# A change to a kernel

A Trainium2 kernel in Tile for eight cores. Each change is traced through the code before it is run; then its result is given, and at the end why.

## The inputs

From the reference program:

~~~python
D_MODEL = 1024
BATCH = 1
SEQ = 256
DEPTH = 2
HEAD_DIM = 64
D_MIX = D_MODEL
N_HEADS_TOTAL = D_MIX // HEAD_DIM
N_HEADS_DIL = N_HEADS_TOTAL // 2
N_LRU_BLOCKS = N_HEADS_TOTAL // 4
N_HEADS_SB = N_HEADS_TOTAL // 4
W_DIL = N_HEADS_DIL * HEAD_DIM
W_LRU = N_LRU_BLOCKS * HEAD_DIM
W_SB = N_HEADS_SB * HEAD_DIM
D_IN = 4 * W_DIL + 2 * W_LRU + 4 * W_SB
ROPE_DIM = HEAD_DIM // 4
ROPE_THETA = 500000.0
DILATED_PATTERNS = ((128, 1), (512, 4), (2048, 16))
CONV_WIDTH = 4
LRU_C = 8.0
Q_BLOCK = 128
EPS = 1e-6
kernel_name = 'hybrid_dilated_rglru_stickbreaking'
_drawn_inputs = setup_float32
def setup_float32(seed: int = 0) -> dict:
    key = jax.random.key(0)
    ks = jax.random.split(key, 13)
    f32 = jnp.float32
    x = jax.random.normal(ks[0], (BATCH, SEQ, D_MODEL), f32)
    norm_gain = 1.0 + 0.02 * jax.random.normal(ks[1], (DEPTH, D_MODEL), f32)
    w_in = jax.random.normal(ks[2], (DEPTH, D_MODEL, D_IN), f32) * D_MODEL ** -0.5
    conv_w = jax.random.normal(ks[3], (DEPTH, CONV_WIDTH, W_LRU), f32) * CONV_WIDTH ** -0.5
    conv_b = 0.01 * jax.random.normal(ks[4], (DEPTH, W_LRU), f32)
    gate_a_w = jax.random.normal(ks[5], (DEPTH, N_LRU_BLOCKS, HEAD_DIM, HEAD_DIM), f32) * HEAD_DIM ** -0.5
    gate_a_b = 0.01 * jax.random.normal(ks[6], (DEPTH, N_LRU_BLOCKS, HEAD_DIM), f32)
    gate_x_w = jax.random.normal(ks[7], (DEPTH, N_LRU_BLOCKS, HEAD_DIM, HEAD_DIM), f32) * HEAD_DIM ** -0.5
    gate_x_b = 0.01 * jax.random.normal(ks[8], (DEPTH, N_LRU_BLOCKS, HEAD_DIM), f32)
    u = jax.random.uniform(ks[9], (DEPTH, W_LRU), f32, minval=0.9, maxval=0.999)
    a0 = u ** (1.0 / LRU_C)
    lru_lambda = jnp.log(a0) - jnp.log1p(-a0)
    w_out = jax.random.normal(ks[10], (DEPTH, D_MIX, D_MODEL), f32) * D_MIX ** -0.5
    final_gain = 1.0 + 0.02 * jax.random.normal(ks[11], (D_MODEL,), f32)
    return {'x': x, 'norm_gain': norm_gain, 'w_in': w_in, 'conv_w': conv_w, 'conv_b': conv_b,
            'gate_a_w': gate_a_w, 'gate_a_b': gate_a_b, 'gate_x_w': gate_x_w, 'gate_x_b': gate_x_b,
            'lru_lambda': lru_lambda, 'w_out': w_out, 'final_gain': final_gain}
def setup_float32(seed=0):
    import zlib
    import numpy as np
    out = dict(_drawn_inputs(seed))
    spreads = {}
    factors = {'norm_gain': 4.688,
     'conv_b': 3.54,
     'gate_a_b': 29.979,
     'gate_x_b': 26.581,
     'final_gain': 8.008}
    for name, (base, spread) in spreads.items():
        noise = np.random.default_rng([zlib.crc32(name.encode()), seed]).standard_normal(out[name].shape)
        drawn = base * np.exp(spread * noise) if base else spread * noise
        out[name] = __import__('jax').numpy.asarray(drawn.astype(out[name].dtype))
    for name, factor in factors.items():
        out[name] = (out[name] * factor).astype(out[name].dtype)
    return out
def setup_inputs():
    return {k: jnp.asarray(v).astype(jnp.bfloat16) for k, v in setup_float32(0).items()}
~~~

## The kernel

This version passes the check below. Lines that stand in the diff are not repeated here, as marked.

~~~python
import numpy as np
import ml_dtypes
from concourse import mybir
import concourse.bass as bass
BF = mybir.dt.bfloat16
F32 = mybir.dt.float32
HF = mybir.dt.float16
# ... lines 8 to 13 stand in the diff
A0, B0, L0, G0, V0, NC = 0, 128, 256, 384, 512, 608
CORES = ("core_a", "core_b", "hbm")
PAIR = ("core_a", "core_b")
GROUPS = [list(range(8))]
def input_shard_spec():
    return {
        "w_out": (None, None, CORES),
        "conv_w": (None, None, PAIR),
        "conv_b": (None, PAIR),
        "gate_a_w": (None, PAIR, None, "hbm"),
        "gate_a_b": (None, PAIR, "hbm"),
        "gate_x_w": (None, PAIR, None, "hbm"),
        "gate_x_b": (None, PAIR, "hbm"),
        "lru_lambda": (None, CORES),
        "final_gain": (CORES,),
    }
def _tables():
    bf = ml_dtypes.bfloat16
    q = np.arange(128)[:, None]
    k = np.arange(128)[None, :]
    def logc(delta):
        c = ((delta >= 0) & (delta <= 128)).astype(np.float64)
# ... lines 36 to 47 stand in the diff
    s = 8.0 ** -0.5
    c16 = np.concatenate([np.cos(ang), np.cos(ang)], 0) * s
    s16 = np.concatenate([-np.sin(ang), np.sin(ang)], 0) * s
    rope = np.concatenate([c16, s16], 0).astype(np.float32)
    sel = np.zeros((8, 64, 32))
    for r in range(8):
        for j in range(32):
            sel[r, (r % 2) * 32 + j, j] = 1.0
    return cb, rope, sel.astype(bf)
def flat(ap):
    return ap.rearrange("p a b -> p (a b)")
def kernel(tc, ins, outs):
    nc = tc.nc
    out = outs[0]
    x_d, w_d, wo_d = ins["x"], ins["w_in"], ins["w_out"]
    cb_np, rope_np, sel_np = _tables()
    cb_d = nc.inline_tensor(cb_np, name="cb")
    rope_d = nc.inline_tensor(rope_np, name="rope")
# ... lines 66 to 145 stand in the diff
        epst = tl([128, 1], F32, "epst")
        V.memset(epst[:], EPS)
        xl = [tl([65, 259], HF, f"xl{l}") for l in range(2)]
        wc = [tl([65, 4, 96], BF, f"wc{l}") for l in range(2)]
        for l in range(2):
            V.memset(w[l][:, :, L0 + 80:L0 + 96], 0.0)
            V.memset(w[l][:, :, L0 + 112:L0 + 128], 0.0)
# ... lines 153 to 192 stand in the diff
            for j in range(4):
                V.tensor_scalar(wc[l][0:64, j, :], gw[:, l, :], cwf[:, l, j:j + 1], None, ALU.mult)
            bp = pt([1, 96], "m")
# ... lines 196 to 210 stand in the diff
        sqo = tl([128, 256], BF, "sqo")
        ssp = tl([128, 2], F32, "ssp")
        ssall = tl([128, 8, 2], F32, "ssall")
        hown = tl([128, 256], BF, "hown")
# ... lines 215 to 382 stand in the diff
                finall = tl([128, 8, 130], F32, "finall")
                fss = fin[:, 128:130]
# ... lines 385 to 394 stand in the diff
                with tc.collective(replica_groups=GROUPS, shared_outs=[finall[:]], sems=1) as cc:
                    inc = cc.remote_dma_broadcast_einops(finall[:], fin[:], remote_sem=cc.sems[0], repeat="R p f -> S p R f")
                    cc.wait_inc(cc.sems[0], inc, acquire=[finall[:]])
                fr = tl([128, 2], F32, "fr")
                V.tensor_reduce(fr[:], finall[:, :, 128:130].rearrange("p r t -> p t r"), AX.X, ALU.add)
                S.activation(fr[:], fr[:], AF.Ln, scale=1.0 / 1024, bias=epst[:])
                S.activation(fr[:], fr[:], AF.Exp, scale=-0.5)
                ot = tl([128, 2, 1024], BF, "ot")
                for t in range(2):
                    V.tensor_scalar(ot[:, t, :].rearrange("p (r c) -> p r c", r=8), finall[:, :, t * 64:(t + 1) * 64].bitcast(BF), fr[:, t:t + 1], None, ALU.mult)
                    eng = nc.sync if t == 0 else nc.scalar
                    eng.dma_start(out=out[0, t * 128:(t + 1) * 128, :], in_=ot[:, t, :])
~~~

## The check

Each version is built for the chip and then run in the instruction-level simulator with its race detector on. The run must end, and the outputs must be finite and agree with the reference within bounds. A version can fail by a data race, a semaphore race, a deadlock, NaN or inf, wrong values, a read of memory that it has not written, or a refusal by the build. The simulator fills memory that was never written with NaN and refuses most reads of bytes that still belong to an earlier tile. Tile gives a tile its slot at its first write; tiles of one tag take their slots in the order in which the code first writes them, while other ready work may be reordered; a deadlock over slots is found when the kernel is built.

## Change 1, to the kernel above

~~~diff
--- before.py
+++ after.py
@@ -8,6 +8,7 @@
 AF = mybir.ActivationFunctionType
 ALU = mybir.AluOpType
 AX = mybir.AxisListType
+ET = mybir.EngineType
 NEG = -30000.0
 EPS = 1e-6
 BIG = 1e19
@@ -36,12 +37,8 @@
         c += (delta >= 0) & (delta % 4 == 0)
         c += (delta >= 0) & (delta % 16 == 0)
         v = np.where(c > 0, np.log(np.maximum(c, 1)), NEG)
-        hi = v.astype(bf)
-        lo = np.where(c > 0, v - hi.astype(np.float64), 0.0).astype(bf)
-        return hi, lo
-    h0, l0 = logc(q - k)
-    h1, l1 = logc(128 + q - k)
-    cb = np.stack([h0, h1, h0, l0, l1, l0], axis=1).astype(bf)
+        return v
+    cb = np.stack([logc(q - k), logc(128 + q - k), logc(q - k)], axis=1).astype(np.float16)
     pos = np.arange(256, dtype=np.float64)
     inv = 500000.0 ** (-np.arange(0, 16, 2, dtype=np.float64) / 16)
     ang = inv[:, None] * pos[None, :]
@@ -66,80 +63,92 @@
     sel_d = nc.inline_tensor(sel_np, name="sel")
     V, S, P, T = nc.vector, nc.scalar, nc.gpsimd, nc.tensor
     with tc.sbuf_pool(name="sb", bufs=1) as sb, tc.psum_pool(name="ps", bufs=1) as ps, \
-            nc.allow_non_contiguous_dma(reason="small parameter loads"):
+            nc.allow_non_contiguous_dma(reason="small parameter loads"), \
+            tc.manual_schedule(engines={ET.PE, ET.Activation, ET.DVE, ET.SP}):
         def tl(shape, dt, name):
             return sb.tile(shape, dt, name=name)
         def pt(shape, tag, dt=F32):
             return ps.tile(shape, dt, tag=tag, name=tag)
         xn = tl([128, 2, 1024], BF, "xn")
-        for t in range(2):
-            nc.sync.dma_start(out=xn[:, t, :], in_=x_d[0, t * 128:(t + 1) * 128, :])
-        pid = nc.sync.partition_id()
-        pair = pid >> 1
         ng = tl([8, 128], BF, "ng")
         gw = tl([64, 2, 96], BF, "gw")
         gbr = tl([1, 2, 64], BF, "gbr")
         cw = tl([64, 2, 4], BF, "cw")
         cvb = tl([64, 2], BF, "cvb")
         lam = tl([32, 2], BF, "lam")
-        q_ = nc.scalar
-        q_.dma_start(out=ng[:], in_=ins["norm_gain"][0, :].rearrange("(k p) -> k p", p=128))
-        q_.dma_start(out=lam[:], in_=ins["lru_lambda"][:, :].rearrange("l c -> c l"))
-        q_.dma_start(out=cw[:], in_=ins["conv_w"][:, :, :].rearrange("l w c -> c l w"))
-        q_.dma_start(out=gw[:, :, 0:32], in_=ins["gate_a_w"][:, 0, :, :].rearrange("l i o -> i l o"))
-        q_.dma_start(out=gw[:, :, 32:64], in_=ins["gate_x_w"][:, 0, :, :].rearrange("l i o -> i l o"))
+        for t in range(2):
+            nc.scalar.dma_start(out=xn[:, t, :], in_=x_d[0, t * 128:(t + 1) * 128, :])
         S.preload_act_table_set("natural_log_exp_and_others")
+        nc.scalar.dma_start(out=gw[:, :, 0:32], in_=ins["gate_a_w"][:, 0, :, :].rearrange("l i o -> i l o"))
+        nc.scalar.dma_start(out=gw[:, :, 32:64], in_=ins["gate_x_w"][:, 0, :, :].rearrange("l i o -> i l o"))
+        nc.sync.dma_start(out=ng[:], in_=ins["norm_gain"][0, :].rearrange("(k p) -> k p", p=128))
+        pid = nc.sync.partition_id()
+        pair = pid >> 1
         w = [tl([128, 8, NC], BF, f"w{l}") for l in range(2)]
         wo = [tl([128, 8, 128], BF, f"wo{l}") for l in range(2)]
         def wload(l, c0, n, src):
             nc.sync.dma_start(
                 out=w[l][:, :, c0:c0 + n],
                 in_=w_d[l].rearrange("(k p) e -> p k e", p=128)[:, :, bass.ds(src, n)])
-        xs_nat = tl([128, 2, 128], BF, "xs_nat")
-        hgb = tl([128, 1], BF, "hgb")
-        for l in range(2):
+        def wload_first(l):
             wload(l, L0, 64, pair * 64 + 2048)
+            wload(l, G0, 64, pid * 64 + 1536)
+            wload(l, G0 + 64, 32, pid * 32 + 2304)
+            wload(l, G0 + 96, 32, pid * 32 + 3328)
+        def wload_q(l):
             wload(l, A0, 64, pid * 64)
             wload(l, A0 + 64, 64, pair * 64 + 2560)
+        def wload_kv(l):
             wload(l, B0, 64, pid * 64 + 512)
-            if l == 0:
-                nc.sync.dma_start(out=gw[:, 0, 64:96], in_=sel_d[bass.ds(pid, 1), :, :].rearrange("a i o -> i (a o)"))
             wload(l, B0 + 64, 64, pair * 64 + 2816)
             wload(l, V0 + 64, 32, pid * 32 + 3072)
             wload(l, V0, 64, pid * 64 + 1024)
-            wload(l, G0 + 64, 32, pid * 32 + 2304)
-            wload(l, G0 + 96, 32, pid * 32 + 3328)
-            wload(l, G0, 64, pid * 64 + 1536)
-            if l == 0:
-                nc.sync.dma_start(out=xs_nat[:], in_=x_d[0].rearrange("(t p) d -> p t d", p=128)[:, :, bass.ds(pid * 128, 128)])
-                nc.sync.dma_start(out=hgb[:], in_=ins["norm_gain"][1, bass.ds(pid * 128, 128)].rearrange("(p a) -> p a", a=1))
+        def woload(l):
             nc.sync.dma_start(out=wo[l][0:64, :, :], in_=wo_d[l, 0:512, :].rearrange("(r p) e -> p r e", p=64))
             nc.sync.dma_start(out=wo[l][64:96, :, :], in_=wo_d[l, 512:768, :].rearrange("(r p) e -> p r e", p=32))
             nc.sync.dma_start(out=wo[l][96:128, :, :], in_=wo_d[l, 768:1024, :].rearrange("(r p) e -> p r e", p=32))
-        gen = tl([128, 6, 128], BF, "gen")
+        xs_nat = tl([128, 2, 128], BF, "xs_nat")
+        hgb = tl([128, 1], BF, "hgb")
+        wload_first(0)
+        nc.sync.dma_start(out=gw[:, 0, 64:96], in_=sel_d[bass.ds(pid, 1), :, :].rearrange("a i o -> i (a o)"))
+        wload_q(0)
+        wload_kv(0)
+        nc.sync.dma_start(out=xs_nat[:], in_=x_d[0].rearrange("(t p) d -> p t d", p=128)[:, :, bass.ds(pid * 128, 128)])
+        nc.sync.dma_start(out=hgb[:], in_=ins["norm_gain"][1, bass.ds(pid * 128, 128)].rearrange("(p a) -> p a", a=1))
+        woload(0)
+        wload_first(1)
+        wload_q(1)
+        zer = tl([128, 256], HF, "zer")
+        V.memset(zer[:], 0.0)
+        gen = tl([128, 8, 128], HF, "gen")
         V.memset(gen[:, 0, :], 0.0)
         P.affine_select(out=gen[:, 0, :], in_=gen[:, 0, :], pattern=[[-1, 128]], base=0, channel_multiplier=1, compare_op=ALU.not_equal, fill=1.0)
         rope = tl([128, 2, 256], F32, "rope")
         V.memset(rope[:, 0, :], 8.0 ** -0.5)
         V.memset(rope[:, 1, :], 0.0)
+        P.dma_start(out=cw[:], in_=ins["conv_w"][:, :, :].rearrange("l w c -> c l w"))
+        P.dma_start(out=gbr[:, :, 0:32], in_=ins["gate_a_b"][:, 0, :].unsqueeze(0))
+        P.dma_start(out=gbr[:, :, 32:64], in_=ins["gate_x_b"][:, 0, :].unsqueeze(0))
+        P.dma_start(out=cvb[:], in_=ins["conv_b"][:, :].rearrange("l c -> c l"))
+        P.dma_start(out=lam[:], in_=ins["lru_lambda"][:, :].rearrange("l c -> c l"))
         P.dma_start(out=rope[0:16, 0, :], in_=rope_d[0:16, :])
         P.dma_start(out=rope[64:80, 1, :], in_=rope_d[16:32, :])
         P.dma_start(out=rope[96:112, 1, :], in_=rope_d[16:32, :])
-        P.dma_start(out=gbr[:, :, 0:32], in_=ins["gate_a_b"][:, 0, :].unsqueeze(0))
-        P.dma_start(out=gbr[:, :, 32:64], in_=ins["gate_x_b"][:, 0, :].unsqueeze(0))
-        P.dma_start(out=cvb[:], in_=ins["conv_b"][:, :].rearrange("l c -> c l"))
-        cb = tl([128, 6, 128], BF, "cbt")
+        cb = tl([128, 3, 128], HF, "cbt")
         P.dma_start(out=cb[:], in_=cb_d[:, :, :])
-        fg = tl([128, 128], BF, "fg")
-        P.dma_start(out=fg[:], in_=ins["final_gain"][:].partition_broadcast(128))
         V.memset(gen[:, 1:4, :], 0.0)
         for i in (1, 3):
             P.affine_select(out=gen[:, i, :], in_=gen[:, i, :], pattern=[[1, 128]], base=0, channel_multiplier=-1, compare_op=ALU.is_gt, fill=NEG)
         V.memset(gen[:, 4, :], -1.0)
-        P.affine_select(out=gen[:, 4, :], in_=gen[:, 4, :], pattern=[[-1, 128]], base=0, channel_multiplier=1, compare_op=ALU.is_gt, fill=0.0)
+        P.affine_select(out=gen[:, 4, :], in_=gen[:, 4, :], pattern=[[-1, 128]], base=0, channel_multiplier=1, compare_op=ALU.is_ge, fill=0.0)
         V.memset(gen[:, 5, :], -1.0)
+        V.memset(gen[:, 6:8, :], 0.0)
+        shc = flat(gen[:, 6:8, :])
+        P.affine_select(out=shc, in_=shc, pattern=[[-1, 256]], base=1, channel_multiplier=1, compare_op=ALU.not_equal, fill=1.0)
         ident, zmask, tri, mones = gen[:, 0, :], gen[:, 1:4, :], gen[:, 4, :], gen[:, 5, :]
-        onesr = tl([128, 128], BF, "onesr")
+        fg = tl([128, 128], BF, "fg")
+        P.dma_start(out=fg[:], in_=ins["final_gain"][:].partition_broadcast(128))
+        onesr = tl([128, 128], HF, "onesr")
         V.memset(onesr[:], 1.0)
         onec = tl([128, 1], BF, "onec")
         V.memset(onec[:], 1.0 / 1024)
@@ -153,40 +162,47 @@
             V.memset(xl[l][0:64, 0:3], 0.0)
             V.memset(xl[l][64:65, :], 1.0)
             V.memset(wc[l][64:65, :, :], 0.0)
-        ngp = pt([128, 8], "m", BF)
-        T.transpose(ngp[:], ng[:], gen[0:8, 0, 0:8])
-        ngT = tl([128, 8], F32, "ngT")
-        V.tensor_copy(ngT[:], ngp[:])
-        ss = tl([128, 2], F32, "ss")
+        dmy = pt([128, 256], "D")
+        def dummy(n):
+            for _ in range(n):
+                T.matmul(dmy[:], zer[:, 0:128], zer[:], start=True, stop=True)
+        dummy(20)
+        cwf = tl([64, 2, 4], F32, "cwf")
+        hgain = tl([128, 1], F32, "hgain")
+        lamf = tl([32, 2], F32, "lamf")
+        le = tl([32, 2], F32, "le")
+        lsl = tl([32, 2], F32, "lsl")
+        ss = tl([128, 3], F32, "ss")
         junk = tl([128, 1024], BF, "junk")
         junk2 = tl([128, 1024], BF, "junk2")
         S.activation(junk[:], xn[:, 0, :], AF.Square, accum_out=ss[:, 0:1])
-        V.scalar_tensor_tensor(junk2[:], xn[:, 1, :], 1.0, xn[:, 1, :], ALU.mult, ALU.mult, accum_out=ss[:, 1:2])
+        V.scalar_tensor_tensor(junk2[:, 0:512], xn[:, 1, 0:512], 1.0, xn[:, 1, 0:512], ALU.mult, ALU.mult, accum_out=ss[:, 1:2])
+        S.activation(junk2[:, 512:1024], xn[:, 1, 512:1024], AF.Square, accum_out=ss[:, 2:3])
+        ngp = pt([128, 8], "m")
+        ngT = tl([128, 8], F32, "ngT")
+        T.matmul(ngp[:], ng[:], gen[0:8, 0, 0:8], start=True, stop=True)
+        V.tensor_copy(ngT[:], ngp[:])
+        V.tensor_tensor(ss[:, 1:2], ss[:, 1:2], ss[:, 2:3], ALU.add)
         rs = tl([128, 2], F32, "rs")
         dr = tl([128, 2, 128], HF, "dr")
-        S.activation(rs[:], ss[:], AF.Ln, scale=1.0 / 1024, bias=epst[:])
+        S.activation(rs[:], ss[:, 0:2], AF.Ln, scale=1.0 / 1024, bias=epst[:])
         S.activation(rs[:], rs[:], AF.Exp, scale=-0.5)
         for t in range(2):
             V.tensor_scalar(dr[:, t, :], ident, rs[:, t:t + 1], None, ALU.mult)
+        dummy(4)
         hT = tl([128, 8, 256], HF, "hT")
-        for k in range(8):
-            tp = pt([128, 256], ("tp0", "tp1", "G", "Z")[k % 4])
+        def trans(k):
+            tp = pt([128, 256], ("tp1", "Z", "B", "A")[k % 4])
             for t in range(2):
                 T.matmul(tp[:, t * 128:(t + 1) * 128], xn[:, t, k * 128:(k + 1) * 128], dr[:, t, :], start=(t == 0), stop=(t == 1))
             if k % 2 == 0:
                 V.tensor_scalar(hT[:, k, :], tp[:], ngT[:, k:k + 1], None, ALU.mult)
             else:
                 S.mul(hT[:, k, :], tp[:], ngT[:, k:k + 1])
-        cwf = tl([64, 2, 4], F32, "cwf")
-        hgain = tl([128, 1], F32, "hgain")
-        lamf = tl([32, 2], F32, "lamf")
-        le = tl([32, 2], F32, "le")
-        lsl = tl([32, 2], F32, "lsl")
-        def prep_rot(l):
-            for c in (A0, B0):
-                dst = L0 + (64 if c == A0 else 96)
-                P.tensor_copy(w[l][:, :, dst:dst + 8], w[l][:, :, c + 8:c + 16])
-                P.tensor_copy(w[l][:, :, dst + 8:dst + 16], w[l][:, :, c:c + 8])
+        def prep_rot(l, c):
+            dst = L0 + (64 if c == A0 else 96)
+            P.tensor_copy(w[l][:, :, dst:dst + 8], w[l][:, :, c + 8:c + 16])
+            P.tensor_copy(w[l][:, :, dst + 8:dst + 16], w[l][:, :, c:c + 8])
         def prep_conv(l):
             if l == 1:
                 V.tensor_copy(gw[:, 1, 64:96], gw[:, 0, 64:96])
@@ -196,15 +212,8 @@
             T.matmul(bp[:], cvb[:, l:l + 1], gw[:, l, :], start=True, stop=True)
             V.tensor_tensor(wc[l][64:65, 3, 0:64], bp[:, 0:64], gbr[:, l, :], ALU.add)
             V.tensor_copy(wc[l][64:65, 3, 64:96], bp[:, 64:96])
-        prep_rot(0)
-        V.tensor_copy(cwf[:], cw[:])
-        prep_conv(0)
-        V.tensor_copy(lamf[:], lam[:])
-        S.activation(le[:], lamf[:], AF.Abs)
-        S.activation(le[:], le[:], AF.Exp, scale=-1.0)
-        S.activation(le[:], le[:], AF.Ln, bias=1.0)
-        V.tensor_scalar(lamf[:], lamf[:], 0.0, 8.0, ALU.min, ALU.mult)
-        V.scalar_tensor_tensor(lsl[:], le[:], -8.0, lamf[:], ALU.mult, ALU.add)
+        prep_rot(0, A0)
+        prep_rot(0, B0)
         yall = [tl([128, 8, 256], HF, f"yall{l}") for l in range(2)]
         hall = tl([128, 8, 256], BF, "hall")
         hg = tl([128, 256], BF, "hg")
@@ -215,168 +224,205 @@
         for l in range(2):
             W = w[l]
             h = hT if l == 0 else hall
+            def mm(p, c0, n, k):
+                T.matmul(p, W[:, k, c0:c0 + n], h[:, k, :], start=(k == 0), stop=(k == 7))
             def projT(tag, c0, n):
                 p = pt([128, 256], tag)
                 for k in range(8):
-                    T.matmul(p[0:n, :], W[:, k, c0:c0 + n], h[:, k, :], start=(k == 0), stop=(k == 7))
+                    mm(p[0:n, :], c0, n, k)
                 return p
-            pL = projT("L", L0, 128)
-            pA = projT("A", A0, 128)
+            gs = tl([128, 256], F32, f"gs{l}")
+            eg = tl([128, 256], F32, f"eg{l}")
+            sg = tl([128, 256], F32, f"sg{l}")
+            eri = tl([64, 256], F32, f"eri{l}")
             Cr, Sr, rbc, rtok = rope[:, 0, :], rope[:, 1, :], None, None
-            if l == 1:
+            if l == 0:
+                pX = pt([64, 256], "L")
+                pG = pt([128, 256], "G")
+                for k in range(4):
+                    trans(k)
+                for k in range(8):
+                    mm(pX[:], L0, 64, k)
+                    if k < 4:
+                        trans(k + 4)
+                S.copy(xl[l][0:64, 3:259], pX[:])
+                V.tensor_copy(cwf[:], cw[:])
+                prep_conv(0)
+                for k in range(8):
+                    mm(pG[:], G0, 128, k)
+                S.copy(gs[:], pG[:])
+                V.tensor_copy(lamf[:], lam[:])
+                S.activation(le[:], lamf[:], AF.Abs)
+                S.activation(le[:], le[:], AF.Exp, scale=-1.0)
+                S.activation(le[:], le[:], AF.Ln, bias=1.0)
+                V.tensor_scalar(lamf[:], lamf[:], 0.0, 8.0, ALU.min, ALU.mult)
+                V.scalar_tensor_tensor(lsl[:], le[:], -8.0, lamf[:], ALU.mult, ALU.add)
+            else:
+                pL = projT("L", L0, 128)
+                pG = projT("G", G0, 128)
                 ssr = tl([128, 2], F32, "ssr")
                 V.tensor_reduce(ssr[:], ssall[:].rearrange("p r t -> p t r"), AX.X, ALU.add)
                 rtok = tl([128, 2], F32, "rtok")
                 S.activation(rtok[:], ssr[:], AF.Ln, bias=epst[:])
                 S.activation(rtok[:], rtok[:], AF.Exp, scale=-0.5)
                 dr2 = tl([128, 2, 128], HF, "dr2")
-                rp = pt([128, 256], "m")
+                rp = pt([128, 256], "Z")
                 for t in range(2):
                     V.tensor_scalar(dr2[:, t, :], ident, rtok[:, t:t + 1], None, ALU.mult)
                     T.matmul(rp[:, t * 128:(t + 1) * 128], onesr[:], dr2[:, t, :], start=(t == 0), stop=(t == 1))
                 rbc = tl([128, 256], F32, "rbc")
                 S.copy(rbc[:], rp[:])
                 crt = tl([128, 2, 256], F32, "crt")
+                V.tensor_tensor(xl[l][0:64, 3:259], pL[0:64, :], rbc[0:64, :], ALU.mult)
+                V.tensor_tensor(gs[:], pG[:], rbc[:], ALU.mult)
                 V.tensor_tensor(crt[:, 0, :], rope[:, 0, :], rp[:], ALU.mult)
                 P.tensor_tensor(crt[:, 1, :], rope[:, 1, :], rbc[:], ALU.mult)
                 Cr, Sr = crt[:, 0, :], crt[:, 1, :]
-            if l == 0:
-                S.copy(xl[l][0:64, 3:259], pL[0:64, :])
-            else:
-                V.tensor_tensor(xl[l][0:64, 3:259], pL[0:64, :], rbc[0:64, :], ALU.mult)
-            pB = projT("B", B0, 128)
+            S.activation(eg[:], gs[:], AF.Exp, scale=-1.0)
+            V.tensor_scalar(eg[:], eg[:], BIG, None, ALU.min)
             pg = pt([96, 256], "m")
             for j in range(4):
                 T.matmul(pg[:], wc[l][:, j, :], xl[l][:, j:j + 256], start=(j == 0), stop=(j == 3))
+            S.activation(eri[:], pg[0:64, :], AF.Exp, scale=-1.0)
+            V.tensor_scalar(eri[:], eri[:], BIG, None, ALU.min)
+            pA = projT("A", A0, 128)
+            S.activation(eg[:], eg[:], AF.Ln, bias=1.0)
+            S.activation(eri[:], eri[:], AF.Ln, bias=1.0)
+            S.activation(eri[:], eri[:], AF.Exp, scale=-1.0)
+            qT = tl([128, 256], HF, f"qT{l}")
+            kT = tl([128, 256], HF, f"kT{l}")
+            V.tensor_tensor(qT[:], pA[:], Cr, ALU.mult)
+            pB = projT("B", B0, 128)
+            if l == 0:
+                pR = pt([128, 256], "tp1")
+                for k in range(8):
+                    mm(pR[64:128, :], L0 + 64, 64, k)
+            else:
+                pR = pL
+            la = tl([128, 4, 256], F32, f"la{l}")
+            a, ix, m, hl = (la[64:96, i, :] for i in range(4))
+            S.activation(a, eri[0:32, :], AF.Exp, scale=lsl[:, l:l + 1])
+            S.activation(eg[:], eg[:], AF.Exp, scale=-1.0)
+            P.tensor_tensor(sg[:], gs[:], eg[:], ALU.mult)
+            tqk = tl([32, 2, 256], HF, f"tqk{l}")
+            V.tensor_tensor(tqk[:, 0, :], pR[64:96, :], Sr[64:96, :], ALU.mult)
+            V.tensor_tensor(tqk[:, 1, :], pR[96:128, :], Sr[96:128, :], ALU.mult)
+            V.tensor_tensor(kT[:], pB[:], Cr, ALU.mult)
+            pZ = pt([128, 3, 128], "Z")
+            T.matmul(flat(pZ[:]), ident, flat(zmask), start=True, stop=False)
+            pS = pt([128, 3, 128], "A")
+            T.matmul(flat(pS[:]), ident, flat(cb[:]), start=True, stop=False)
+            pW = pt([128, 3, 128], "L")
+            T.matmul(flat(pW[:]), ident, flat(zmask), start=True, stop=False)
+            T.matmul(flat(pZ[:, 0:2, :]), kT[64:128, 0:128], qT[64:128, :], start=False, stop=False)
+            T.matmul(pZ[:, 2, :], kT[64:128, 128:256], qT[64:128, 128:256], start=False, stop=True)
+            ez = tl([128, 3, 128], F32, f"ez{l}")
+            S.activation(ez[:], pZ[:], AF.Exp)
+            V.tensor_tensor(qT[0:32, :], qT[0:32, :], tqk[:, 0, :], ALU.add)
+            V.tensor_tensor(kT[0:32, :], kT[0:32, :], tqk[:, 1, :], ALU.add)
+            T.matmul(pS[:, 0, :], qT[0:64, 0:128], kT[0:64, 0:128], start=False, stop=False)
+            T.matmul(flat(pS[:, 1:3, :]), qT[0:64, 128:256], kT[0:64, :], start=False, stop=True)
+            V.tensor_scalar(ez[:], ez[:], BIG, None, ALU.min)
+            V.scalar_tensor_tensor(m, a, 0.99999994, a, ALU.min, ALU.mult)
+            S.activation(m, m, AF.Ln, scale=-1.0, bias=1.0)
+            S.activation(ez[:], ez[:], AF.Ln, bias=1.0)
             pv = pt([128, 2, 96], "tp1")
             for t in range(2):
                 for k in range(8):
                     T.matmul(pv[:, t, :], h[:, k, t * 128:(t + 1) * 128], W[:, k, V0:V0 + 96], start=(k == 0), stop=(k == 7))
             v = tl([128, 2, 96], HF, f"v{l}")
-            qT = tl([128, 256], HF, f"qT{l}")
-            kT = tl([128, 256], HF, f"kT{l}")
-            V.tensor_tensor(qT[:], pA[:], Cr, ALU.mult)
-            tqk = tl([32, 2, 256], HF, f"tqk{l}")
-            V.tensor_tensor(tqk[:, 0, :], pL[64:96, :], Sr[64:96, :], ALU.mult)
-            V.tensor_tensor(tqk[:, 1, :], pL[96:128, :], Sr[96:128, :], ALU.mult)
-            V.tensor_tensor(kT[:], pB[:], Cr, ALU.mult)
-            pZ = pt([128, 3, 128], "Z")
-            T.matmul(flat(pZ[:]), ident, flat(zmask), start=True, stop=False)
-            T.matmul(flat(pZ[:, 0:2, :]), kT[64:128, 0:128], qT[64:128, :], start=False, stop=False)
-            T.matmul(pZ[:, 2, :], kT[64:128, 128:256], qT[64:128, 128:256], start=False, stop=True)
-            V.tensor_tensor(qT[0:32, :], qT[0:32, :], tqk[:, 0, :], ALU.add)
-            V.tensor_tensor(kT[0:32, :], kT[0:32, :], tqk[:, 1, :], ALU.add)
-            pS = pt([128, 3, 128], "A")
-            T.matmul(flat(pS[:]), ident, flat(cb[:, 0:3, :]), start=True, stop=False)
-            T.matmul(flat(pS[:]), ident, flat(cb[:, 3:6, :]), start=False, stop=False)
-            T.matmul(pS[:, 0, :], qT[0:64, 0:128], kT[0:64, 0:128], start=False, stop=False)
-            T.matmul(flat(pS[:, 1:3, :]), qT[0:64, 128:256], kT[0:64, :], start=False, stop=True)
-            pG = projT("G", G0, 128)
-            eri = tl([64, 256], F32, f"eri{l}")
-            S.activation(eri[:], pg[0:64, :], AF.Exp, scale=-1.0)
-            V.tensor_scalar(eri[:], eri[:], BIG, None, ALU.min)
-            S.activation(eri[:], eri[:], AF.Ln, bias=1.0)
-            S.activation(eri[:], eri[:], AF.Exp, scale=-1.0)
-            la = tl([128, 4, 256], F32, f"la{l}")
-            a, ix, m, hl = (la[64:96, i, :] for i in range(4))
-            zc = tl([128, 3, 128], F32, f"zc{l}")
-            zl = tl([128, 3, 128], F32, f"zl{l}")
-            V.tensor_scalar(zc[:], pZ[:], 43.0, None, ALU.min)
-            S.activation(zl[:], zc[:], AF.Exp)
             nm = tl([128, 2], F32, f"nm{l}")
             V.tensor_reduce(nm[:, 0:1], pS[:, 0, :], AX.X, ALU.max, negate=True)
             V.tensor_reduce(nm[:, 1:2], flat(pS[:, 1:3, :]), AX.X, ALU.max, negate=True)
-            S.activation(zl[:], zl[:], AF.Ln, bias=1.0)
             pe = tl([128, 3, 128], HF, f"pe{l}")
             sm = tl([128, 2], F32, f"sm{l}")
+            S.activation(m, m, AF.Exp, scale=0.5)
             S.activation(pe[:, 0, :], pS[:, 0, :], AF.Exp, bias=nm[:, 0:1], accum_out=sm[:, 0:1])
             S.activation(flat(pe[:, 1:3, :]), flat(pS[:, 1:3, :]), AF.Exp, bias=nm[:, 1:2], accum_out=sm[:, 1:2])
+            V.tensor_tensor(ix, pg[64:96, :], eri[32:64, :], ALU.mult)
+            sp = tl([128, 3, 128], HF, f"sp{l}")
+            V.scalar_tensor_tensor(sp[:], pZ[:], 30000.0, ez[:], ALU.min, ALU.max)
+            T.matmul(flat(pW[:]), tri, flat(sp[:]), start=False, stop=False)
+            T.matmul(pW[:, 1, :], mones, sp[:, 2, :], start=False, stop=True)
+            stick = tl([128, 3, 128], HF, f"stick{l}")
+            S.activation(stick[:], pW[:], AF.Exp)
             for t in range(2):
                 if l == 0:
-                    S.copy(v[:, t, :], pv[:, t, :])
+                    V.tensor_copy(v[:, t, :], pv[:, t, :])
                 else:
-                    S.mul(v[:, t, :], pv[:, t, :], rtok[:, t:t + 1])
-            sp = tl([128, 3, 128], HF, f"sp{l}")
-            V.scalar_tensor_tensor(sp[:], pZ[:], 30000.0, zl[:], ALU.min, ALU.max)
-            lsg = tl([128, 3, 128], HF, f"lsg{l}")
-            P.tensor_tensor(lsg[:], zc[:], zl[:], ALU.subtract)
-            pW = pt([128, 3, 128], "L")
-            T.matmul(pW[:, 2, :], tri, sp[:, 2, :], start=True, stop=False)
-            T.matmul(flat(pW[:, 0:2, :]), tri, flat(sp[:, 0:2, :]), start=False, stop=False)
-            T.matmul(pW[:, 1, :], mones, sp[:, 2, :], start=False, stop=False)
-            T.matmul(flat(pW[:]), ident, flat(lsg[:]), start=False, stop=True)
-            ws = tl([128, 3, 128], HF, f"ws{l}")
-            S.activation(ws[:], pW[:], AF.Exp)
-            S.activation(a, eri[0:32, :], AF.Exp, scale=lsl[:, l:l + 1])
-            V.tensor_tensor(ix, pg[64:96, :], eri[32:64, :], ALU.mult)
-            V.scalar_tensor_tensor(m, a, 0.99999994, a, ALU.min, ALU.mult)
-            S.activation(m, m, AF.Ln, scale=-1.0, bias=1.0)
-            S.activation(m, m, AF.Exp, scale=0.5)
+                    V.tensor_scalar(v[:, t, :], pv[:, t, :], rtok[:, t:t + 1], None, ALU.mult)
+            pd = pt([128, 2, 32], "tp1")
+            T.matmul(pd[:, 0, :], shc[:, 0:128], v[:, 0, 64:96], start=True, stop=False)
+            T.matmul(pd[:, 1, :], shc[:, 128:256], v[:, 0, 64:96], start=False, stop=False)
+            T.matmul(pd[:, 1, :], shc[:, 0:128], v[:, 1, 64:96], start=False, stop=True)
+            dv = tl([128, 2, 32], HF, f"dv{l}")
+            V.tensor_tensor(dv[:], pd[:], v[:, :, 64:96], ALU.subtract)
+            V.tensor_tensor(ix, ix, m, ALU.mult)
             rsm = tl([128, 2], F32, f"rsm{l}")
             dg = tl([128, 2, 128], HF, f"dg{l}")
-            pPT = pt([128, 3, 128], "tp1")
+            V.reciprocal(rsm[:], sm[:])
+            for t in range(2):
+                V.tensor_scalar(dg[:, t, :], ident, rsm[:, t:t + 1], None, ALU.mult)
+            pPT = pt([128, 3, 128], "B")
             pT = tl([128, 3, 128], HF, f"pT{l}")
-            for t in range(2):
-                V.reciprocal(rsm[:, t:t + 1], sm[:, t:t + 1])
-                V.tensor_scalar(dg[:, t, :], ident, rsm[:, t:t + 1], None, ALU.mult)
             for b in range(3):
                 T.matmul(pPT[:, b, :], pe[:, b, :], dg[:, min(b, 1), :], start=True, stop=True)
-            V.tensor_copy(pT[:], pPT[:])
-            py = pt([64, 256], "B")
-            T.matmul(py[:, 0:128], v[:, 0, 0:64], pT[:, 0, :], start=True, stop=True)
-            T.matmul(py[:, 128:256], v[:, 0, 0:64], pT[:, 1, :], start=True, stop=False)
+            S.copy(pT[:], pPT[:])
+            y = tl([128, 256], HF, f"y{l}")
+            V.tensor_tensor_scan(hl, a, ix, 0.0, ALU.mult, ALU.add)
+            V.tensor_tensor(y[64:96, :], hl, sg[64:96, :], ALU.mult)
+            pys = pt([32, 256], "Z")
+            T.matmul(pys[:], v[:, 0, 64:96], shc, start=True, stop=False)
+            T.matmul(pys[:, 128:256], v[:, 1, 64:96], shc[:, 0:128], start=False, stop=False)
+            T.matmul(pys[:], dv[:, 0, :], flat(stick[:, 0:2, :]), start=False, stop=False)
+            T.matmul(pys[:, 128:256], dv[:, 1, :], stick[:, 2, :], start=False, stop=True)
+            py = pt([64, 256], "tp1")
+            T.matmul(py[:], v[:, 0, 0:64], flat(pT[:, 0:2, :]), start=True, stop=False)
             T.matmul(py[:, 128:256], v[:, 1, 0:64], pT[:, 2, :], start=False, stop=True)
-            eg = tl([128, 256], F32, f"eg{l}")
-            sg = tl([128, 256], F32, f"sg{l}")
-            gs = pG
-            if l == 1:
-                gs = tl([128, 256], F32, "gs")
-                V.tensor_tensor(gs[:], pG[:], rbc[:], ALU.mult)
-            S.activation(eg[:], gs[:], AF.Exp, scale=-1.0)
-            V.tensor_scalar(eg[:], eg[:], BIG, None, ALU.min)
-            S.activation(eg[:], eg[:], AF.Ln, bias=1.0)
-            S.activation(eg[:], eg[:], AF.Exp, scale=-1.0)
-            V.tensor_tensor(sg[:], gs[:], eg[:], ALU.mult)
-            V.tensor_tensor(ix, ix, m, ALU.mult)
-            V.tensor_tensor_scan(hl, a, ix, 0.0, ALU.mult, ALU.add)
-            pys = pt([32, 256], "tp0")
-            T.matmul(pys[:, 0:128], v[:, 0, 64:96], ws[:, 0, :], start=True, stop=True)
-            T.matmul(pys[:, 128:256], v[:, 0, 64:96], ws[:, 1, :], start=True, stop=False)
-            T.matmul(pys[:, 128:256], v[:, 1, 64:96], ws[:, 2, :], start=False, stop=True)
-            y = tl([128, 256], HF, f"y{l}")
+            V.tensor_tensor(y[96:128, :], pys[:], sg[96:128, :], ALU.mult)
             V.tensor_tensor(y[0:64, :], py[:], sg[0:64, :], ALU.mult)
-            V.tensor_tensor(y[64:96, :], hl, sg[64:96, :], ALU.mult)
-            V.tensor_tensor(y[96:128, :], pys[:], sg[96:128, :], ALU.mult)
-            if l == 0:
-                prep_rot(1)
-                prep_conv(1)
-                V.tensor_copy(hgain[:], hgb[:])
             Y = yall[l]
-            pieces = ((0, 96), (96, 128))
-            with tc.collective(replica_groups=GROUPS, shared_outs=[Y[:]], sems=2) as cc:
+            pieces = ((64, 96), (96, 128), (0, 64))
+            with tc.collective(replica_groups=GROUPS, shared_outs=[Y[:]], sems=3) as cc:
                 incs = [cc.remote_dma_broadcast_einops(Y[p0:p1], y[p0:p1, :], remote_sem=cc.sems[i], repeat="R p f -> S p R f")
                         for i, (p0, p1) in enumerate(pieces)]
                 for i, (p0, p1) in enumerate(pieces):
                     cc.wait_inc(cc.sems[i], incs[i], acquire=[Y[p0:p1]])
             if l == 0:
+                V.memset(w[1][:, 0, B0:B0 + 1], 0.0)
+                V.memset(w[1][:, 0, B0 + 64:B0 + 65], 0.0)
+                V.memset(w[1][:, 0, V0:V0 + 1], 0.0)
+                V.memset(w[1][:, 0, V0 + 64:V0 + 65], 0.0)
+                wload_kv(1)
+                prep_conv(1)
+                V.tensor_copy(hgain[:], hgb[:])
+                prep_rot(1, A0)
+                prep_rot(1, B0)
                 po = pt([128, 256], "A")
                 for t in range(2):
                     T.matmul(po[:, t * 128:(t + 1) * 128], xs_nat[:, t, :], ident, start=(t == 0), stop=False)
-                for p0, p1 in pieces:
+                dummy(8)
+                for i, (p0, p1) in enumerate(pieces):
                     for r in range(8):
-                        T.matmul(po[:], wo[0][p0:p1, r, :], Y[p0:p1, r, :], start=False, stop=(r == 7 and p1 == 128))
-                V.tensor_scalar(hg[:], po[:], hgain[:], None, ALU.mult)
+                        T.matmul(po[:], wo[0][p0:p1, r, :], Y[p0:p1, r, :], start=False, stop=(r == 7 and i == 2))
                 S.activation(sqo[:], po[:], AF.Square)
-                V.tensor_copy(hown[:], po[:])
+                for t in range(2):
+                    c = slice(t * 128, t * 128 + 128)
+                    V.tensor_scalar(hg[:, c], po[:, c], hgain[:], None, ALU.mult)
                 pss = pt([128, 2], "B")
                 for t in range(2):
                     T.matmul(pss[:, t:t + 1], sqo[:, t * 128:(t + 1) * 128], onec[:], start=(t == 0), stop=(t == 1))
                 V.tensor_copy(ssp[:], pss[:])
+                V.tensor_copy(hown[:], po[:])
+                dummy(12)
                 with tc.collective(replica_groups=GROUPS, shared_outs=[hall[:], ssall[:]], sems=2) as cc:
-                    inc = cc.remote_dma_broadcast_einops(hall[:], hg[:], remote_sem=cc.sems[0], repeat="R p f -> S p R f")
+                    inc = cc.remote_dma_broadcast_einops(hall[:, :, 0:128], hg[:, 0:128], remote_sem=cc.sems[0], repeat="R p f -> S p R f")
                     inc2 = cc.remote_dma_broadcast_einops(ssall[:], ssp[:], remote_sem=cc.sems[1], repeat="R p f -> S p R f")
+                    inc += cc.remote_dma_broadcast_einops(hall[:, :, 128:256], hg[:, 128:256], remote_sem=cc.sems[0], repeat="R p f -> S p R f")
+                    cc.wait_inc(cc.sems[1], inc2, acquire=[ssall[:]])
                     cc.wait_inc(cc.sems[0], inc, acquire=[hall[:]])
-                    cc.wait_inc(cc.sems[1], inc2, acquire=[ssall[:]])
+                V.memset(wo[1][:, 0, 0:1], 0.0)
+                woload(1)
             else:
                 fin = tl([128, 130], F32, "fin")
                 finb = fin[:, 0:128].bitcast(BF)
@@ -385,10 +431,11 @@
                 po = [pt([128, 128], "AG"[t]) for t in range(2)]
                 for t in range(2):
                     T.matmul(po[t][:], hown[:, t * 128:(t + 1) * 128], ident, start=True, stop=False)
-                for p0, p1 in pieces:
+                dummy(8)
+                for i, (p0, p1) in enumerate(pieces):
                     for t in range(2):
                         for r in range(8):
-                            T.matmul(po[t][:], Y[p0:p1, r, t * 128:(t + 1) * 128], wo[1][p0:p1, r, :], start=False, stop=(r == 7 and p1 == 128))
+                            T.matmul(po[t][:], Y[p0:p1, r, t * 128:(t + 1) * 128], wo[1][p0:p1, r, :], start=False, stop=(r == 7 and i == 2))
                 for t in range(2):
                     S.activation(junk[:, 0:128], po[t][:], AF.Square, accum_out=fss[:, t:t + 1])
                     V.tensor_tensor(finb[:, t * 128:(t + 1) * 128], po[t][:], fg[:], ALU.mult)
~~~

### Trace

1. The hunks, in diff order.
 - `ET` is added. `logc` returns one table, and `cb` becomes fp16 [128,3,128].
 - `manual_schedule` covers PE, Activation, DVE and SP. Loads are reordered and split into helpers. `zer` is added. `gen` becomes fp16 with 8 blocks, `tri` uses `is_ge`, and `shc` is new.
 - `dummy` writes tag "D". `ss` is [128,3]. `ngp` is a matmul. `trans(k)` uses tags tp1, Z, B, A. `prep_rot` takes a column.
 - The layer body is reordered. Stick-breaking uses `stick`, `dv`, `pd`, and `ez` replaces `zc`/`zl`.
 - The Y collective has three pieces and three semaphores. Late loads of layer 1 sit behind small memsets. The `hall` broadcast is in two halves.

2. PSUM space. The tags are D, m, L, G, tp1, Z, B, A: eight, with `bufs=1`. The largest tile is [128,3,128] fp32, 1536 bytes, one bank. `tp0` is gone and D takes its place, so 8 of 8 banks.

3. Does any fixed engine order wait on itself through a slot? For layer 0, tp1 goes trans 0, trans 4, `pR`, `pv`, `pd`, `py`.
 - trans 4 waits for the DVE evacuation of trans 0. `pR` waits for trans 4. `pv` waits for the two `tqk` reads, which DVE issues before anything needing `pv`. `pd` waits for the `v` copies, which need `pv` and earlier work. `py` waits for `dv`.
 - Z: trans 1, trans 5, `pZ`, `pys`. `pys` waits for `sp` and `ez`, both earlier on their engines.
 - A: trans 3, trans 7, `pA`, `pS`, `po`. `pS` waits for the `qT` product.
 - B: trans 2, trans 6, `pB`, `pPT`, `pss`. L: `pX`, `pW`. m: `ngp`, `bp`, `pg`, then `bp` of layer 1.
 - Layer 1: `rp` in Z waits for the layer 0 `y[96:128]`. `pW` in L waits for `tqk` from `pR = pL`. Each release precedes, on its engine, any instruction that needs the new tile. No cycle appears.

4. Projection loop of layer 0. trans 0..3 run first. At k=0, `mm` reads `hT[:,0]` and trans 4 follows. At k=3, trans 7 follows. At k=4..7 only `mm` runs, on slices already written. `pG` then reads all eight. Columns L0..L0+63 come from `wload_first`; `pR` uses L0+64..L0+127, filled by `prep_rot` and the zero memsets. `pR[64:128, :]` starts at column tile 64, a legal start, and only partitions 64–127 are read.

5. Is the new stick formula the same function? With S_k = exp(-sum of sp over j≥k), each weight is S_{k+1} − S_k. Abel summation gives y_q = v_{q-1} + sum S_k(v_{k-1} − v_k).
 - `shc` fills 1 where p − f + 1 = 0, so f = p+1. `pd[:,0]` row 0 is 0 and row m is v[m−1]. `pd[:,1]` row 0 is v0[127], from column 128; row 1 is v1[0].
 - `pys` gets v[f−1] for f=1..128 from `v[:,0]`, and v1[f−129] for f=129..255. Column 0 is 0.
 - `tri` is −1 for p ≥ m, the inclusive sum. `mones` adds the second key block into `pW[:,1]`. Masked cells hold −30000, so `stick` is 0; their `sp` is max(−30000, 0) = 0. The sum matches.

6. Accumulation flags. In `pd`, the first matmul has `start=True` and the second region starts with `start=False`. The Trainium skill's PSUM page states that a start clears the written-bits of the whole bank over the written quadrants, so columns of `pd[:,1]` are overwritten first and added to second. `pW`, `pys` and `py` start over their full used width.

7. Can `ez` carry inf into a result? `S.activation(ez[:], pZ[:], AF.Exp)` now has no clamp before it. The gain factor 4.688 gives q and k a spread near 4.7, so z has a spread near 22; values above 88.7 are likely somewhere, and Exp then overflows fp32. `V.tensor_scalar(ez[:], ez[:], BIG, None, ALU.min)` turns +inf into 1e19 before Ln, giving about 43.7. `scalar_tensor_tensor(... 30000.0, ez, min, max)` then picks z itself. No NaN forms, and no output sees the inf. A check that objects to a transient inf would object here; the printed lines do not decide that.

8. fp16 ranges. −30000 is a multiple of 16 and exact. log 3 rounds within about 5e-4. `ident`, 1.0 and −1.0 are exact. Mixed bf16 and fp16 operands occur already in `xn` against `dr`.

9. Three pieces into one `po`. Rows 64–95 and then 96–127 are 32-row operands, both accumulating into bank A in layer 0. The Trainium skill's PSUM page says TensorE writes from different row tiles of one mode into one bank can collide, and earlier the pieces were 96 and 32 rows high. Between them stands only `wait_inc(cc.sems[1])`, which may already be met. On silicon this hazard is real: the eighth matmul at row 64 and the first at row 96 can overlap. Layer 1 puts eight `po[1]` matmuls between the two uses of `po[0]`. Whether an instruction-level simulator overlaps two matmuls of one in-order PE stream is not shown.

10. Semaphores. Each Y piece has its own semaphore and increment. `inc +=` totals the two halves on `sems[0]`, and one wait takes that total, so no partial wait can be met by the wrong half. `ssall` keeps `sems[1]`.

11. New reads. `wload_kv(1)` overwrites the memset cells, then `prep_rot(1, B0)` reads the one at column B0. `woload(1)` writes all of `wo[1]` before layer 1 reads it. `ss[:,2:3]` is written by Square before the add. `zer` is memset before `dummy`. `gs` is in SBUF, so the Pool product for `sg` is legal. Two-SBUF-input DVE operations start in the same quadrants, as `qT[0:32]` with `tqk`, and `hl` with `sg[64:96]`.

12. Weighing. Slots, data flow and arithmetic close. Two risks remain: the adjacent 32-row tiles in `po`, possible only if the tool models row-tile overlap, and the transient inf, certain in kind but removed by the BIG clamp. The riskiest new access is `ez`, closed for the values by the `ALU.min` line. The forecast is a pass, with a PSUM bank conflict as the main alternative.

Verdict before the run: it passes the check (chance of passing: 60 in 100).

### Result

The version produced NaN or inf.

~~~text
concourse.bass_interp.WorkerFailure: Worker process crashed during simulation: 1 (exit code 1), 2 (exit code 1), 3 (exit code 1), 4 (exit code 1), 5 (exit code 1), 6 (exit code 1), 7 (exit code 1), 8 (exit code 1)
Worker 1 raised bass_rust.NonfiniteError: dt.float32@Z_382_set:[[384, 128], [1, 384]]_acted has 2 nonfinite elements, 0.004069010416666666%
(The other workers' errors are in this exception's `raised`, and on stderr.)
~~~

## Trying a fix

Step 7 found this fault. The 2 nonfinite elements named on `Z_382`, [128, 384] fp32, are that step's transient inf, from `Exp` on `pZ`; worker 1's check precedes the `BIG` line. The repair must bound the input of `Exp`; the bound also makes the `BIG` line unnecessary.

~~~diff
--- before.py
+++ after.py
@@ -318,10 +318,10 @@
             T.matmul(pZ[:, 2, :], kT[64:128, 128:256], qT[64:128, 128:256], start=False, stop=True)
             ez = tl([128, 3, 128], F32, f"ez{l}")
-            S.activation(ez[:], pZ[:], AF.Exp)
+            V.tensor_scalar(ez[:], pZ[:], 43.0, None, ALU.min)
+            S.activation(ez[:], ez[:], AF.Exp)
             V.tensor_tensor(qT[0:32, :], qT[0:32, :], tqk[:, 0, :], ALU.add)
             V.tensor_tensor(kT[0:32, :], kT[0:32, :], tqk[:, 1, :], ALU.add)
             T.matmul(pS[:, 0, :], qT[0:64, 0:128], kT[0:64, 0:128], start=False, stop=False)
             T.matmul(flat(pS[:, 1:3, :]), qT[0:64, 128:256], kT[0:64, :], start=False, stop=True)
-            V.tensor_scalar(ez[:], ez[:], BIG, None, ALU.min)
             V.scalar_tensor_tensor(m, a, 0.99999994, a, ALU.min, ALU.mult)
             S.activation(m, m, AF.Ln, scale=-1.0, bias=1.0)
~~~

`Exp` now sees at most 43 and gives about 4.7e18, which is finite; above 43 the later max still picks z, so `sp` is unchanged in meaning. The new DVE instruction waits for `pZ`, whose operands DVE wrote earlier, so no cycle forms. No tile is added. The main risk is a second fault hidden so far, such as a race in the reordered loads or the three pieces of Y. A pass is more likely. Chance of passing: 77 in 100.

The patched version failed with a data race.

~~~text
concourse.bass_interp.WorkerRaceCondition: Worker process crashed during simulation: 2 (exit code 1), 3 (exit code 1), 5 (exit code 1), 6 (exit code 1), 8 (exit code 1)
Worker 2 raised bass_rust.PsumBankConflict: PSUM bank conflict (core 1): PE WRITE(A_497) and the earlier PE WRITE(A_497) both use PSUM bank 7, partitions 0-31, and nothing orders them: the earlier instruction is PE instruction #284 and engine PE is only synchronized with PE instructions through #246. PSUM collision: two Tensor Engine matmuls from different row tiles (stationary operands at SBUF partitions 64 and 96, tiling mode 32x128) write the same PSUM bank quadrant (partitions 0-127 and 0-127) without ordering. The PE array runs different row tiles of one tiling mode concurrently; on trn2  [cut]
[cut]
~~~

### A second try, on top of the first

The first fault is gone: no nonfinite value is reported, and the collision that step 9 weighed now shows. The message, cut after "on trn2", names two PE writes of `A_497`, bank 7, with stationary operands at SBUF partitions 64 and 96, mode 32x128. They are the `(64, 96)` and `(96, 128)` passes over `pieces` into one `po`. Each pass has 8 matmuls per tile, and `wait_inc` puts no order between them. The new split of `pieces` set this off; the earlier version used rows 0-95 and 96-127. Layer 1 has the same pair in each `po[t]`. A repair must keep two row tiles of one mode out of a bank. Separate banks need free PSUM and an added sum, so both loops regroup rows, while the three sends remain.

~~~diff
--- before.py
+++ after.py
@@ -403,7 +403,7 @@
                     T.matmul(po[:, t * 128:(t + 1) * 128], xs_nat[:, t, :], ident, start=(t == 0), stop=False)
                 dummy(8)
-                for i, (p0, p1) in enumerate(pieces):
+                for p0, p1 in ((96, 128), (0, 96)):
                     for r in range(8):
-                        T.matmul(po[:], wo[0][p0:p1, r, :], Y[p0:p1, r, :], start=False, stop=(r == 7 and i == 2))
+                        T.matmul(po[:], wo[0][p0:p1, r, :], Y[p0:p1, r, :], start=False, stop=(r == 7 and p0 == 0))
                 S.activation(sqo[:], po[:], AF.Square)
                 for t in range(2):
@@ -433,8 +433,8 @@
                     T.matmul(po[t][:], hown[:, t * 128:(t + 1) * 128], ident, start=True, stop=False)
                 dummy(8)
-                for i, (p0, p1) in enumerate(pieces):
+                for p0, p1 in ((96, 128), (0, 96)):
                     for t in range(2):
                         for r in range(8):
-                            T.matmul(po[t][:], Y[p0:p1, r, t * 128:(t + 1) * 128], wo[1][p0:p1, r, :], start=False, stop=(r == 7 and i == 2))
+                            T.matmul(po[t][:], Y[p0:p1, r, t * 128:(t + 1) * 128], wo[1][p0:p1, r, :], start=False, stop=(r == 7 and p0 == 0))
                 for t in range(2):
                     S.activation(junk[:, 0:128], po[t][:], AF.Square, accum_out=fss[:, t:t + 1])
~~~

Rows 96-127 form the only 32-row tile, and rows 0-95 need the full-height mode, the same two shapes that the passing version accumulated in one bank. All 128 rows are still summed once, and no bank is added. The matmuls on rows 0-95 now depend on two of the Y semaphores, which Tile must combine. The reversed order of the two shapes and a fault later in layer 1 are the remaining risks; a pass is likely. Chance of passing: 84 in 100.

The patched version passed the check.

The patched version passes, so both faults are closed under the check; it was not run on a chip. The first patch bounds the input of `Exp`, and the second removes equal-mode row tiles from `po`. Three sends remain, but the matmuls on rows 64-95 now wait for the piece with rows 0-63 as well, an early start given up. The layer 1 hunk was not tested alone. The second try says that a repair must keep two row tiles of one mode out of a bank; that is stricter than the rule, since a real order between their writes would also do.

## Why change 1 failed

Two rules decide the case. The first is that a non-finite activation result ends the run, even if a later line clamps it. It comes from the first message, which names an activated tile and no output, and the check's list names "NaN or inf" without limiting it to outputs. The first kernel was protected because it clamped first: `V.tensor_scalar(zc[:], pZ[:], 43.0, None, ALU.min)`. By the failing code's arithmetic no output would see the inf; no run on a chip is shown.

The second is that TensorE writes from different row tiles of one tiling mode into one PSUM bank and quadrant need an order between them, which their place in one engine's stream does not give. It is stated by the second message and by the Trainium skill's PSUM page. Until the change, `pieces = ((0, 96), (96, 128))` never put two such tiles into `po`.

The trace in hindsight. Step 7 found the line, the spread of 22 and the limit of 88.7, then left it open: "the printed lines do not decide that". The check's list, and the removed `zc` line that clamped ahead of Exp, were printed evidence. Step 12 then decided it the wrong way: it treated the `ALU.min` line as closing the risk, as if only a value reaching an output counted.

Step 9's suspicion did not cause the first result, but it was right: the second run reports that collision, hidden until then by the inf. Its open question, whether the simulator would overlap two matmuls of one PE stream, does not decide the case: that message reports only that nothing orders them. The patched version multiplies rows 96-127 and then rows 0-95 in both layers and passes, so the check accepts a 32-row tile beside a 96-row one in either order.

Step 9 is wrong to place `wait_inc(cc.sems[1])` between the two pieces: that call only declares the count and holds no engine, and it is the later reads of `Y[96:128]` that wait. The slot, shift-matrix and semaphore counts of steps 3, 5 and 10 hold.

To carry over. When a change moves a clamp from the input of an Exp to its output, estimate the largest input from the test's scales and compare it with about 88.7 for fp32; under this checker the overflow itself fails, whatever the next line does. When it cuts the rows of an accumulation into new pieces, check that no two different row tiles of one mode write the same bank and quadrant with nothing but their place in the TensorE queue to order them.
